# A change to a kernel

A Trainium2 kernel in raw Bass. Each change is traced through the code before it is run; then its result is given, and at the end why.

## The inputs

From the reference program:

~~~python
D_MODEL = 1024
BATCH = 1
SEQ = 256
DEPTH = 2
DEC_BATCH = 8
DEC_SEQ = 8
PAST_LEN = 1024
PAGE_SIZE = 128
D_MIX = D_MODEL
D_A = D_MIX // 2
H_A = 4
DV_A = D_A // H_A
DQK_A = DV_A // 2
D_B = D_MIX - D_A
H_B = 4
DK_B = D_B // H_B
DV_B = D_B // H_B
CONV_W = 4
CHUNK = 64
Q_BLOCK = 128
D_FF = 2816
N_EXPERTS = 8
TOP_K = 2
D_FF_E = 2816
ALPHA = (2 * DEPTH) ** 0.25
BETA_INIT = (8 * DEPTH) ** -0.25
LN_EPS = 1e-5
N_DENSE = (DEPTH + 1) // 2
N_MOE = DEPTH // 2
A_Q = 2 * H_A * DQK_A
A_K = 2 * H_A * DQK_A
A_V = H_A * DV_A
B_QKV = 3 * D_B
B_BETA = H_B
B_DECAY = H_B
B_GATE = D_B
D_IN = A_Q + A_K + A_V + B_QKV + B_BETA + B_DECAY + B_GATE
SPLIT_IDX = (A_Q, A_Q + A_K, A_Q + A_K + A_V, A_Q + A_K + A_V + B_QKV,
             A_Q + A_K + A_V + B_QKV + B_BETA, A_Q + A_K + A_V + B_QKV + B_BETA + B_DECAY)
kernel_name = 'hymba_diffattn_gdn_deepnorm_adaln_step'
~~~

The reference program's inputs, by name, type and shape:

~~~text
x_prompt: float32 [1, 256, 1024]
x_sample: float32 [8, 8, 1024]
cache_k: float32 [2, 80, 128, 4, 128]
cache_v: float32 [2, 80, 128, 4, 128]
state_conv: float32 [2, 8, 3, 1536]
state_delta: float32 [2, 8, 4, 128, 128]
page_table: int32 [8, 8]
c_prompt: float32 [1, 1024]
c_sample: float32 [8, 1024]
w_in: float32 [2, 1024, 3592]
w_out: float32 [2, 1024, 1024]
lam_params: float32 [2, 4, 64]
subln_a: float32 [2, 128]
conv_w: float32 [2, 4, 1536]
a_log: float32 [2, 4]
dt_bias: float32 [2, 4]
norm_b: float32 [2, 128]
ada_w: float32 [2, 1024, 6144]
ada_b: float32 [2, 6144]
ln1_g: float32 [2, 1024]
ln1_b: float32 [2, 1024]
ln2_g: float32 [2, 1024]
ln2_b: float32 [2, 1024]
dense_w_up: float32 [1, 1024, 5632]
dense_w_down: float32 [1, 2816, 1024]
moe_router: float32 [1, 1024, 8]
moe_router_b: float32 [1, 8]
moe_w_up: float32 [1, 8, 1024, 5632]
moe_w_down: float32 [1, 8, 2816, 1024]
~~~

## The kernel

This version passes the check below. Parts that the changes do not touch are left out, as marked.

~~~python
from contextlib import ExitStack
import math
import numpy as np
import concourse.bass as bass
from concourse import mybir
ALU = mybir.AluOpType
ACT = mybir.ActivationFunctionType
AX = mybir.AxisListType
F32 = mybir.dt.float32
I32 = mybir.dt.int32
P = 128
D = 1024
KT = D // P
SEQ = 256
NSEQ = 8
DSEQ = 8
NS = NSEQ * DSEQ
NTOK = SEQ + NS
DEPTH = 2
H = 4
DQK = 64
PAST = 1024
PAGE = 128
NPG = PAST // PAGE
NPOOL = 80
# ... lines 26 to 33 left out
NEG = -1e30
LAM_INIT = [0.8 - 0.6 * math.exp(-0.3 * l) for l in range(DEPTH)]
SLOPE = [2.0 ** (-8.0 * (h + 1) / H) for h in range(H)]
LEVELS = [1, 2, 4, 8, 16, 32, 64]
TILES = [(0, 128), (128, 128), (256, 64)]
RING = 6
CH = 256
ADA_CH = 6 * D // CH
# ... lines 42 to 48 left out
POS_WIN = [2 * ADA_CH, 2 * ADA_CH + N_WIN + N_VO + MLP_POS]
POS_VO = [p + N_WIN for p in POS_WIN]
POS_MLP = [p + N_VO for p in POS_VO]
C_ID, C_TRI, C_TRIS, C_SAME, C_LEV = 0, 128, 256, 320, 384
C_SEQM = C_LEV + 7 * 128
# ... lines 54 to 60 stand in the diff
    j, i = np.arange(P)[:, None], np.arange(P)[None, :]
    c[:, C_ID:C_ID + P] = j == i
    c[:, C_TRI:C_TRI + P] = j <= i
    js, is_ = j[:NS], i[:, :NS]
    c[:NS, C_TRIS:C_TRIS + NS] = (js <= is_) & (js // DSEQ == is_ // DSEQ)
    c[:NS, C_SAME:C_SAME + NS] = js // DSEQ == is_ // DSEQ
    for n, s in enumerate(LEVELS):
        c[:, C_LEV + n * P:C_LEV + (n + 1) * P] = (i // (2 * s) == j // (2 * s)) & (i % (2 * s) >= s) & (j % (2 * s) < s)
# ... lines 69 to 90 stand in the diff
    def __call__(self, ins):
        self.n += 1
# ... lines 93 to 96 left out
    def done(self, per, times):
        assert self.n - self.start == per, (self.n - self.start, per)
        self.extra, self.n = 0, self.start + per * times
def trunk_kernel(nc, x_p, x_s, cache_k, cache_v, st_conv, st_delta, ptab, c_p, c_s, w_in, w_out, lam_p,
# ... lines 101 to 103 left out
    with ExitStack() as ctx:
        def sb(name, shape, dt=F32):
            return ctx.enter_context(nc.sbuf_tensor(name, shape, dt))
        def sem(name):
            return ctx.enter_context(nc.semaphore(name))
        ps = ctx.enter_context(nc.psum_tensor("ps", [P, 8, 512], F32))
# ... lines 110 to 113 left out
        pA = big[:, 0:12 * NTOK].rearrange("p (f t) -> p f t", t=NTOK)
# ... lines 115 to 121 left out
        va = sb("va", [P, 3, 512])
        ring = sb("ring", [P, RING, KT * CH])
# ... lines 124 to 134 stand in the diff
        rstd = sb("rstd", [P, 2, NTOK])
        lnv = sb("lnv", [P, NTOK])
        wba = sb("wba", [P, DEPTH, KT, 8])
        wr = sb("wr", [P, KT, NE])
        small = sb("small", [P, 128])
# ... lines 140 to 143 left out
        lamc = sb("lamc", [P, DEPTH, 2])
        adt = sb("adt", [P, 2, DEPTH, H])
        brb = sb("brb", [P, NE])
        pt_sb = sb("pt_sb", [1, NSEQ * NPG], I32)
        rowb = mixT[:, :, :].rearrange("p k t -> p (k t)")[0:27, 0:3 * 512]
        tail = sb("tail", [P, 12, 27])
# ... lines 150 to 170 stand in the diff
        Gb_e, bbs, DT, LT, QK, LM, X, XT, PP, rT, rr, vn, kd, qd, oG, sG = [g4() for _ in range(16)]
        kdm = DT, LT
        off[0] = 0
        hrow = cut(3 * D).rearrange("p (a n) -> p a n", a=3)
# ... lines 175 to 178 left out
        ident = C[:, C_ID:C_ID + P]
# ... lines 180 to 183 left out
        s_pt = sem("page_table_loaded")
        s_ones = sem("ones_written")
        s_full = [sem(f"chunk_loaded_{i}") for i in range(RING)]
        s_chunk = sem("chunk_done")
        s_vecT = sem("vectors_transposed")
# ... lines 189 to 194 stand in the diff
        s_mean = sem("ln_mean")
        s_xc = sem("ln_centered")
# ... lines 197 to 231 left out
        s_qb = sem("q_blocks")
        s_kf = [sem(f"k_page_{i}") for i in range(4)]
# ... lines 234 to 240 stand in the diff
        s_sE = sem("s_exp")
# ... lines 242 to 248 stand in the diff
        s_os = sem("attn_summed")
        s_or = sem("attn_rstd")
# ... lines 251 to 280 left out
        s_mB = sem("gdn_mixed")
# ... lines 282 to 297 left out
        s_cb = sem("expert_sum_psum")
        s_fa = sem("expert_summed")
# ... lines 300 to 306 stand in the diff
        s_cd = sem("dve_chain")
        s_ca = sem("act_chain")
# ... lines 309 to 311 left out
        def full(pos, e=0):
            return s_full[pos % RING], 16 * (pos // RING + 1) + e * (16 * MLP_POS // RING)
        def chunk(pos):
            return ring[:, pos % RING, :].rearrange("p (k n) -> p k n", n=CH)
# ... lines 316 to 318 left out
        def tables(sp):
            def ld(dst, src):
                N_TAB[0] += 16
                sp.dma_start(dst, src).then_inc(s_tab, 16)
# ... lines 323 to 327 left out
            for n, v in enumerate((ln1_g, ln1_b, ln2_g, ln2_b)):
                ld(vrow[16 * n:16 * n + 16, 2, :], v.rearrange("l (f p) -> (l f) p", p=P))
            ld(vrow[0:8, 3, :], c_p.rearrange("a (f p) -> (a f) p", p=P))
            ld(vrow[8:72, 3, :], c_s.rearrange("a (f p) -> (a f) p", p=P))
            ld(xrow[:, 0:2, :], x_p[0].rearrange("(a p) n -> p a n", p=P))
# ... lines 333 to 339 stand in the diff
                ld(adt[:, 0, l, :], a_log[l:l + 1, :].to_broadcast([P, H]))
                ld(adt[:, 1, l, :], dt_bias[l:l + 1, :].to_broadcast([P, H]))
            ld(wr[:], m_r[0].rearrange("(k p) n -> p k n", p=P))
            ld(brb[:], m_rb[0:1, :].to_broadcast([P, NE]))
        N_TABLES = 16 * 26
        @block.sync
        def _(sp):
            tables(sp)
            assert N_TAB[0] == N_TABLES, N_TAB[0]
            sp.dma_start(pt_sb[:], ptab.rearrange("(o a) b -> o (a b)", o=1)).then_inc(s_pt, 16)
            def load(dst, src, pos, e=0, first=False):
                if not first:
                    sp.wait_ge(s_chunk, pos - RING + 1 + e * MLP_POS)
                sp.dma_start(dst, src).then_inc(full(pos)[0], 16)
            for c in range(RING):
                load(chunk(c), wsrc(ada_w[0], CH * c), c, first=True)
            for l in range(DEPTH):
                with sp.Fori(1 if l == 0 else 0, ADA_CH // RING) as i:
                    for c in range(RING):
                        sp.wait_ge(s_chunk, ADA_CH * l + c - RING + 1 + i * RING)
                        sp.dma_start(chunk(c), wsrc(ada_w[l], i * (RING * CH) + CH * c)).then_inc(s_full[c], 16)
            def mlp(w_up, w_dn, pos, e=0):
# ... lines 362 to 370 left out
                for p in range(pos + MLP_CH, pos + MLP_POS):
                    sp.wait_ge(s_chunk, p - RING + 1 + e * MLP_POS)
                    sp.sem_inc(full(p)[0], 16)
            for l in range(DEPTH):
                for c in range(N_WIN):
                    load(chunk(POS_WIN[l] + c), wsrc(w_in[l], WIN_COLS[c]), POS_WIN[l] + c)
                if l > 0:
                    sp.wait_ge(s_chunk, POS_VO[l - 1] + N_VO)
                sp.dma_start(rowb[0:24, :], st_conv[l].rearrange("s r n -> (s r) n")).then_inc(s_hist, 16)
                for c in range(2):
                    load(chunk(POS_VO[l] + c), wsrc(w_in[l], 1024 + CH * c), POS_VO[l] + c)
# ... lines 382 to 387 stand in the diff
                        mlp(mw_up[0, bass.ds(e, 1)].rearrange("o a b -> (o a) b"),
                            mw_dn[0, bass.ds(e, 1)].rearrange("o a b -> (o a) b"), POS_MLP[1], e)
        @block.gpsimd
        def _(pool):
            link = Chain(pool, s_cp)
            nc.gpsimd.memset(onesm[:], 1.0).then_inc(s_ones, 1)
            nc.gpsimd.memset(mean1[:], 1.0 / D).then_inc(s_ones, 1)
            nc.gpsimd.memset(cols[:, 0:1], LN_EPS).then_inc(s_ones, 1)
            nc.gpsimd.memset(cols[:, 1:2], 1e-6).then_inc(s_ones, 1)
# ... lines 397 to 402 stand in the diff
                pool.dma_start(dst, src).then_inc(s_out, 16)
            for l in range(DEPTH):
                if l > 0:
                    pool.wait_ge(s_mB, 3 * l)
                    pool.wait_ge(s_out, 16 * 8 * l)
                nc.gpsimd.memset(qbd[:], 0.0).then_inc(s_qbz, 1)
                def pages(s):
                    for p in range(NPG):
                        pg = pool.value_load(pt_sb[0:1, bass.ds(s * NPG + p, 1)], min_val=0, max_val=NPOOL - 1)
                        if p >= 4 or not isinstance(s, int) or s > 0 or l > 0:
# ... lines 413 to 425 stand in the diff
                pool.wait_ge(s_va, 2 * (l + 1))
                store(v_p[l, 0].rearrange("(a p) h d -> p a (h d)", p=P), va[:, 0:2, :])
                store(v_s[l].rearrange("s t h d -> (s t) (h d)"), va[0:NS, 2, :])
# ... lines 429 to 443 left out
            pool.wait_ge(s_out, 16 * 18)
        @block.tensor
        def _(pe):
            mm, tr = nc.tensor.matmul, nc.tensor.transpose
# ... lines 448 to 489 left out
            def expert(e, slots, rows):
# ... lines 491 to 507 left out
                for d in range(4):
                    if d >= 2:
                        pe.wait_ge(s_fr, e * 4 + d - 1)
                    for i, (f0, nf) in enumerate(DN_ROWS):
# ... lines 512 to 516 left out
                        m.then_inc(s_chunk, 1 + (MLP_POS - MLP_CH if d == 3 and i == 2 else 0))
                pe.wait_ge(s_fr, e * 4 + 4)
                for k in range(KT):
                    if k >= 2:
                        pe.wait_ge(s_fa, KT + e * KT + k - 1)
                    for s_, (r0, nr) in enumerate(rows):
                        m = mm(ps[:, 6 + k % 2, 0:NTOK], frow[0:nr, s_, k * P:(k + 1) * P], GT[0:nr, s_, :],
# ... lines 524 to 530 stand in the diff
            for k in range(KT):
                if k >= 4:
                    pe.wait_ge(s_lnin, k - 3)
                for t, (c0, nt) in enumerate(TILES):
# ... lines 535 to 553 stand in the diff
                for c in range(N_WIN):
# ... lines 555 to 557 left out
                    two_tiles(w, 2 * (c % 4), hT).then_inc(s_chunk, 1)
# ... lines 559 to 568 left out
                for c in range(2):
# ... lines 570 to 574 left out
                    m.then_inc(s_chunk, 1)
# ... lines 576 to 607 left out
                for u, (h, qt) in enumerate(units):
# ... lines 609 to 619 left out
                    for kb in range(qt + 1):
                        m = mm(ps[:, 5 + u % 2, 0:P], va[:, kb, h * P:(h + 1) * P], ptr[:, u % 2, kb * P:(kb + 1) * P],
# ... lines 622 to 682 stand in the diff
                        pe.wait_ge(s_or, H * l + h - 1)
                    mm(ps[:, h % 2, 0:NTOK], onesm[:], ctmp[:, h % 2, :], start=True, stop=True).then_inc(s_os, 1)
# ... lines 685 to 687 left out
                for T, (c0, nt) in enumerate(TILES):
# ... lines 689 to 693 left out
                    if n > 0:
                        pe.wait_ge(s_mB, n)
# ... lines 696 to 822 left out
        def _(act):
            A = nc.scalar.activation
            link = Chain(act, s_ca)
            def ln_stats(n):
# ... lines 827 to 831 left out
                A(rstd[:, 0, :], lnv[:], ACT.Exp, scale=-0.5).then_inc(s_rstd, 1)
            def ln_mod(n, l, half):
                ln_stats(n)
                for k in range(KT):
                    act.wait_ge(s_xn, 4 * n + k // 2 + 1)
                    A(hT[:, k, 0:SEQ], xc[:, k, 0:SEQ], ACT.Identity, scale=mod[:, l, 24 * half + 8 + k, 0:1],
                      bias=mod[:, l, 24 * half + k, 0:1]).then_inc(s_h, 1)
            def ln_post(n, l, half):
                ln_stats(n)
                for k in range(KT):
                    act.wait_ge(s_xn, 4 * n + k // 2 + 1)
                    c = 32 * half + 8 * l + k
                    A(xT[:, k, :], xc[:, k, :], ACT.Identity, scale=vecT[:, 2, c:c + 1],
                      bias=vecT[:, 2, c + 16:c + 17]).then_inc(s_lnin, 1)
            def rinv(out, psum, scale, bias, last):
                act.wait_ge(*last)
# ... lines 848 to 860 stand in the diff
                act.wait_ge(s_lam, 3 * l + 1)
                A(lamw[:, 2:4], lamw[:, 0:2], ACT.Exp).then_inc(s_lam, 1)
                ln_mod(4 * l, l, 0)
                for c in range(N_WIN):
                    act.wait_ge(s_chunk, POS_WIN[l] + c + 1)
# ... lines 866 to 869 left out
                    elif c < 10:
                        f = 2 * (c - 4)
                        A(pB[:, f:f + 2, 3:3 + SEQ], ps[:, b:b + 2, 0:SEQ], ACT.Copy)
                        A(pBs[:, f:f + 2, :, 3:11], ps[:, b:b + 2, SEQ:NTOK].rearrange("p a (s r) -> p a s r", r=8),
                          ACT.Copy).then_inc(s_pev, 1)
                    else:
                        f = 8 + 2 * (c - 10)
                        A(pA[:, f:f + 2, :], ps[:, b:b + 2, 0:NTOK], ACT.Silu).then_inc(s_pev, 1)
                act.wait_ge(s_histT, l + 1)
                act.wait_ge(s_pev, N_WIN * (l + 1))
                A(pBs[:, :, :, 0:3], ps[:, 7, 0:288].rearrange("p (f s r) -> p f s r", f=12, r=3), ACT.Copy).then_inc(s_histc, 1)
                A(tail[:, :, 0:3], pB[:, :, SEQ:SEQ + 3], ACT.Copy)
                A(tail[:, :, 3:27].rearrange("p f (s r) -> p f s r", r=3), pBs[:, :, :, 8:11], ACT.Copy).then_inc(s_tail, 1)
# ... lines 883 to 901 left out
                A(small[:, 36:48].rearrange("p (t e) -> p t e", e=4), small[:, 0:24].rearrange("p (t e) -> p t e", e=8)[:, :, 0:4], ACT.Exp, scale=-1.0).then_inc(s_bta, 1)
                for u in range(8):
# ... lines 904 to 906 left out
                    for m_ in range(2):
                        m = A(scb[:, u % 2, 512 * m_:512 * m_ + nk], scb[:, u % 2, 512 * m_:512 * m_ + nk], ACT.Exp,
                              bias=small[:, 100 + 4 * (u % 2) + m_:101 + 4 * (u % 2) + m_],
                              accum_out=small[:, 102 + 4 * (u % 2) + m_:103 + 4 * (u % 2) + m_])
# ... lines 911 to 916 left out
                    A(ptr[:, u % 2, 0:nk], ps[:, 4, 0:nk], ACT.Copy).then_inc(s_pTc, 1)
# ... lines 918 to 965 stand in the diff
                        if h >= 2:
                            act.wait_ge(s_os, H * l + h - 1)
                        A(ctmp[:, h % 2, :], oA[:, h, :], ACT.Square).then_inc(s_oq, 1)
# ... lines 969 to 974 left out
                for T, (c0, nt) in enumerate(TILES):
# ... lines 976 to 982 left out
                    A(small[0:nt, 120:124], small[0:nt, 120:124], ACT.Exp).then_inc(s_gE, 1)
# ... lines 984 to 1040 left out
        def _(dve):
# ... lines 1042 to 1057 left out
            def ln_mod(n, l, half):
# ... lines 1059 to 1061 left out
                V.tensor_tensor(seqs(hT[:, :, SEQ:]), seqs(hT[:, :, SEQ:]), per_seq(l, 24 * half, 8), ALU.add).then_inc(s_hs, 1)
                V.tensor_scalar(xT[:], xT[:], ALPHA, None, ALU.mult).then_inc(s_xa, 1)
            def residual(src, k0, l, half):
# ... lines 1065 to 1071 left out
                V.tensor_tensor(xT[:, k0:k0 + 2, SEQ:], xT[:, k0:k0 + 2, SEQ:], ctmp[:, :, 0:NS], ALU.add).then_inc(s_lnin, 2)
            for k in range(KT):
                dve.wait_ge(s_xt, k + 1)
                V.tensor_copy(xT[:, k, :], ps[:, 1 + k % 4, 0:NTOK]).then_inc(s_lnin, 1)
            dve.wait_ge(s_vec, 3)
# ... lines 1077 to 1086 stand in the diff
                    f = 24 * half + 8
                    V.tensor_scalar(mod[:, l, f:f + 8, :], mod[:, l, f:f + 8, :], 1.0, None, ALU.add).then_inc(s_mod, 1)
            for l in range(DEPTH):
                for a in range(2):
                    link(V.tensor_tensor(ctmp[:, 0, 0:64], lamb[:, l, 128 * a:128 * a + 64], lamb[:, l, 128 * a + 64:128 * a + 128], ALU.mult))
                    m = V.tensor_reduce(lamw[:, a:a + 1], ctmp[:, 0, 0:64], AX.X, ALU.add)
                    if a == 0:
                        link(m)
                m.then_inc(s_lam, 1)
# ... lines 1096 to 1103 stand in the diff
                ln_mod(4 * l, l, 0)
                dve.wait_ge(s_ba, l + 1)
                link(V.tensor_copy(small[:, 0:16], ps[:, 6, 0:16]))
                V.tensor_copy(small[0:NS, 16:24], ps[0:NS, 6, 16:24]).then_inc(s_bae, 1)
# ... lines 1108 to 1115 left out
                for c in range(2):
                    dve.wait_ge(s_chunk, POS_VO[l] + c + 1)
# ... lines 1118 to 1158 left out
                def p_max(uu):
# ... lines 1160 to 1168 left out
                    V.tensor_reduce(small[:, 100 + 4 * (uu % 2):102 + 4 * (uu % 2)],
                                    scb[:, uu % 2, 0:1024].rearrange("p (a n) -> p a n", a=2)[:, :, 0:nk],
                                    AX.X, ALU.max, negate=True).then_inc(s_pM, 1)
                def p_probs(uu):
# ... lines 1173 to 1179 left out
                    V.scalar_tensor_tensor(out=p1, in0=p2, scalar=small[:, b + 1:b + 2], in1=p1, op0=ALU.mult, op1=ALU.add).then_inc(s_pA, 1)
                p_max(0)
                for uu in range(8):
# ... lines 1183 to 1231 stand in the diff
                    V.scalar_tensor_tensor(out=mixT[:, h, :], in0=oA[:, h, :], scalar=lamw[:, 5:6], in1=rstd[:, h % 2, :],
                                           op0=ALU.mult, op1=ALU.mult).then_inc(s_mA, 1)
                dve.wait_ge(s_mA, H * (l + 1))
                if l > 0:
                    dve.wait_ge(s_out, 16 * 8 * l)
# ... lines 1237 to 1414 left out
~~~

## The check

Each version is built for the chip and then run in the instruction-level simulator with its race detector on. The run must end, and the outputs must be finite and agree with the reference within bounds. A version can fail by a data race, a semaphore race, a deadlock, NaN or inf, wrong values, a read of memory that it has not written, or a refusal by the build. The simulator fills memory that was never written with NaN and refuses most reads of bytes that still belong to an earlier tile.

## Change 1, to the kernel above

~~~diff
--- before.py
+++ after.py
@@ -54,7 +54,10 @@
 C_LOW = C_SEQM + 8
 C_ROW = C_LOW + 64
 C_IOTA = C_ROW + 3
-NC = C_IOTA + NTOK
+C_GRP = C_IOTA + NTOK
+C_PAIR = C_GRP + 9
+NC = C_PAIR + 2 * NSEQ // 2 * DSEQ
+NPAIR = NSEQ // 2
 CLASSES = [(128, [(0, 128)]), (224, [(0, 128), (128, 96)]), (NTOK, TILES)]
 def constant_tables():
     c = np.zeros((P, NC), np.float32)
@@ -69,22 +72,27 @@
     c[:NS, C_SEQM:C_SEQM + 8] = np.arange(NS)[:, None] // DSEQ == np.arange(8)[None, :]
     e, f = np.arange(8)[:, None], np.arange(8)[None, :]
     c[:, C_LOW:C_LOW + 64] = (f < e).astype(np.float32).reshape(1, 64)
-    row = np.arange(64)
-    c[:64, C_ROW] = [SLOPE[r // 16] for r in row]
-    c[:64, C_ROW + 1] = (row // 8) % 2 == 0
-    c[:64, C_ROW + 2] = (row // 8) % 2 == 1
+    row = np.arange(P)
+    rh, ra, rm, rt = row // 32, (row // 16) % 2, (row // 8) % 2, row % 8
+    c[:, C_ROW] = [SLOPE[h] for h in rh]
+    c[:, C_ROW + 1] = rm == 0
+    c[:, C_ROW + 2] = rm == 1
+    c[:, C_GRP:C_GRP + 9] = (row % 32)[:, None] == np.arange(9)[None, :]
+    for a in range(2):
+        c[:, C_PAIR + 32 * a:C_PAIR + 32 * (a + 1)] = (ra == a)[:, None] & ((8 * rh + rt)[:, None] == np.arange(32)[None, :])
     c[:, C_IOTA:C_IOTA + NTOK] = np.arange(1, NTOK + 1)[None, :]
     dp = np.full((P, 2, SEQ), NEG, np.float32)
     for qt in range(2):
         q, k = qt * P + np.arange(P)[:, None], np.arange(SEQ)[None, :]
         dp[:, qt] = np.where(q >= k, k - q, NEG)
-    t = (row % 8)[:, None]
-    ds = (np.arange(PAST)[None, :] - (PAST + t)).astype(np.float32)
-    dn = np.full((64, NSEQ, NS), NEG, np.float32)
-    for s in range(NSEQ):
-        for u in range(DSEQ):
-            dn[:, s, s * DSEQ + u] = np.where(u <= t[:, 0], u - t[:, 0], NEG)
-    return c, dp.reshape(P, 2 * SEQ), ds, dn.reshape(64, NSEQ * NS)
+    ds = (np.arange(PAST)[None, :] - (PAST + rt[:, None])).astype(np.float32)
+    dn = np.full((P, NPAIR, NS), NEG, np.float32)
+    for i in range(NPAIR):
+        for u in range(NS):
+            seen = (2 * i + ra == u // DSEQ) & (u % DSEQ <= rt)
+            dn[:, i, u] = np.where(seen, u % DSEQ - rt, NEG)
+    return c, dp.reshape(P, 2 * SEQ), ds, dn.reshape(P, NPAIR * NS)
+REGION = 12512
 class Chain:
     def __init__(self, eng, sem):
         self.eng, self.sem, self.n, self.extra, self.start = eng, sem, 0, 0, 0
@@ -124,11 +132,11 @@
         mod = sb("mod", [P, DEPTH, 48, 9])
         vrow = sb("vrow", [P, 4, P])
         vecT = sb("vecT", [P, 3, P])
-        siluC = sb("siluC", [P, KT, 9])
+        siluC = sb("siluC", [P, KT, 32])
         C = sb("C", [P, NC])
         dP = sb("dP", [P, 2, SEQ])
-        dS = sb("dS", [64, PAST])
-        dN = sb("dN", [64, NSEQ, NS])
+        dS = sb("dS", [P, PAST])
+        dN = sb("dN", [P, NPAIR, NS])
         onesm = sb("onesm", [P, P])
         mean1 = sb("mean1", [P, P])
         cols = sb("cols", [P, 4])
@@ -150,21 +158,21 @@
         kst = sb("kst", [P, 3, 512])
         ctmp = sb("ctmp", [P, 2, NTOK])
         Sp = sb("Sp", [P, H, P])
-        region = sb("region", [P, 12512])
+        region = sb("region", [P, REGION])
         off = [0]
         def cut(n):
             off[0] += n
-            assert off[0] <= 12512, off[0]
+            assert off[0] <= REGION, off[0]
             return region[:, off[0] - n:off[0]]
         vring = cut(8 * 512).rearrange("p (a n) -> p a n", a=8)
         kring = cut(4 * 512).rearrange("p (a n) -> p a n", a=4)
         ktb = cut(2 * 512).rearrange("p (a n) -> p a n", a=2)
         scb = cut(2 * (PAST + NS)).rearrange("p (a n) -> p a n", a=2)
-        ptb = cut(9 * 64).rearrange("p (a n) -> p a n", a=9)
-        atb = cut(9 * 32).rearrange("p (a n) -> p a n", a=9)
-        qbd = cut(2 * 256).rearrange("p (a h n) -> p a h n", a=2, h=H)
+        ptb = cut(9 * P).rearrange("p (a n) -> p a n", a=9)
+        qbd = cut(2 * H * 32).rearrange("p (a h n) -> p a h n", a=2, h=H)
+        ob = cut(2 * P).rearrange("p (a n) -> p a n", a=2)
         oA = cut(H * NTOK).rearrange("p (h t) -> p h t", h=H)
-        ptr = cut(2 * 256).rearrange("p (a n) -> p a n", a=2)
+        ptr = ptb[:, 0:4, :].rearrange("p a n -> p (a n)").rearrange("p (a n) -> p a n", a=2)
         off[0] = 0
         Ss = cut(NSEQ * H * P).rearrange("p (s h v) -> p s h v", s=NSEQ, h=H)
         g4 = lambda: cut(512)
@@ -189,6 +197,8 @@
         s_vec = sem("vectors_copied")
         s_xt = sem("x_transposed")
         s_silc = sem("silu_c")
+        s_adE = sem("mod_rows")
+        s_adT = sem("mod_turned")
         s_modev = sem("mod_copied")
         s_mod = sem("mod_ready")
         s_lnin = sem("ln_input")
@@ -234,7 +244,6 @@
         s_vf = [sem(f"v_page_{i}") for i in range(8)]
         s_kt = sem("k_page_transposed")
         s_ktA = sem("k_page_copied_act")
-        s_ktD = sem("k_page_copied_dve")
         s_kmm = sem("k_page_scored")
         s_sS = sem("s_scores")
         s_sM = sem("s_max")
@@ -242,7 +251,10 @@
         s_sP = sem("s_probs")
         s_sT = sem("s_probsT_psum")
         s_sTc = sem("s_probsT")
-        s_sA = sem("s_probs_diff")
+        s_sTd = sem("s_probsT_last")
+        s_vd = sem("v_page_used")
+        s_ob = sem("s_pv_rows")
+        s_oT = sem("s_pv_turned")
         s_sV = sem("s_pv")
         s_sO = sem("s_out")
         s_oq = sem("attn_squared")
@@ -300,7 +312,6 @@
         s_sil = sem("gate_silu")
         s_ff = sem("ff_ready")
         s_turn = sem("values_begun")
-        s_vturn = sem("v_pages_begun")
         s_yT = sem("y_rows_psum")
         s_y = sem("y_rows")
         s_out = sem("outputs_stored")
@@ -333,7 +344,7 @@
             ld(xrow[0:NS, 2, :], x_s.rearrange("s t n -> (s t) n"))
             ld(dP[:], t_dp.rearrange("p (a n) -> p a n", a=2))
             ld(dS[:], t_ds)
-            ld(dN[:], t_dn.rearrange("p (a n) -> p a n", a=NSEQ))
+            ld(dN[:], t_dn.rearrange("p (a n) -> p a n", a=NPAIR))
             for l in range(DEPTH):
                 ld(wba[:, l, :, :], w_in[l][:, 3072:3080].rearrange("(k p) n -> p k n", p=P))
                 ld(lamb[:, l, :], lam_p[l:l + 1].rearrange("o a b -> o (a b)").to_broadcast([P, 256]))
@@ -382,6 +393,21 @@
                 for c in range(4):
                     load(chunk(POS_VO[l] + 2 + c), wsrc(w_out[l], CH * c), POS_VO[l] + 2 + c)
                 if l == 0:
+                    sp.wait_ge(s_pt, 16)
+                else:
+                    sp.wait_ge(s_mB, 3 * l)
+                    sp.wait_ge(s_out, 16 * 8 * l)
+                def v_pages(s):
+                    for p in range(NPG):
+                        pg = sp.value_load(pt_sb[0:1, bass.ds(s * NPG + p, 1)], min_val=0, max_val=NPOOL - 1)
+                        if l or not isinstance(s, int):
+                            sp.wait_ge(s_vd, 64 * l + s * NPG + p - 7)
+                        sp.dma_start(vring[:, p, :], cache_v[l, bass.ds(pg, 1)].rearrange("o k h d -> (o k) (h d)")
+                                     ).then_inc(s_vf[p], 16)
+                v_pages(0)
+                with sp.Fori(1, NSEQ) as s:
+                    v_pages(s)
+                if l == 0:
                     mlp(dw_up[0], dw_dn[0], POS_MLP[0])
                 else:
                     with sp.Fori(0, NE) as e:
@@ -397,6 +423,7 @@
             nc.gpsimd.memset(cols[:, 2:3], -0.5 * math.log(P)).then_inc(s_ones, 1)
             nc.gpsimd.memset(cols[:, 3:4], 1.0).then_inc(s_ones, 1)
             nc.gpsimd.memset(small[:], 0.0).then_inc(s_ones, 1)
+            nc.gpsimd.memset(siluC[:], 0.0).then_inc(s_ones, 1)
             pool.wait_ge(s_pt, 16)
             n_out = 0
             def store(dst, src):
@@ -413,13 +440,6 @@
                             pool.wait_ge(s_kt, 64 * l + s * NPG + p - 3)
                         pool.dma_start(kring[:, p % 4, :], cache_k[l, bass.ds(pg, 1)].rearrange("o k h d -> (o k) (h d)")
                                        ).then_inc(s_kf[p % 4], 16)
-                    if not isinstance(s, int) or s > 0 or l > 0:
-                        pool.wait_ge(s_sV, 8 * l + s)
-                    pool.sem_inc(s_vturn, 1)
-                    for p in range(NPG):
-                        pg = pool.value_load(pt_sb[0:1, bass.ds(s * NPG + p, 1)], min_val=0, max_val=NPOOL - 1)
-                        pool.dma_start(vring[:, p, :], cache_v[l, bass.ds(pg, 1)].rearrange("o k h d -> (o k) (h d)")
-                                       ).then_inc(s_vf[p], 16)
                 pages(0)
                 with pool.Fori(1, NSEQ) as s:
                     pages(s)
@@ -524,7 +544,7 @@
                                start=(s_ == 0), stop=(s_ == len(rows) - 1))
                     m.then_inc(s_cb, 1)
             pe.wait_ge(s_tab, N_TABLES)
-            pe.wait_ge(s_ones, 7)
+            pe.wait_ge(s_ones, 8)
             for b, n in enumerate((100, 96, 64, 72)):
                 m = tr(ps[:, 0, b * P:b * P + n], vrow[0:n, b, :], ident[0:n, 0:n])
             m.then_inc(s_vecT, 1)
@@ -535,19 +555,31 @@
                     m = tr(ps[:, 1 + k % 4, c0:c0 + nt], xrow[0:nt, t, k * P:(k + 1) * P], ident[0:nt, 0:nt])
                 m.then_inc(s_xt, 1)
             pe.wait_ge(s_silc, 1)
+            def turn_mod(c, n):
+                pe.wait_ge(s_adE, n + 1)
+                if not (isinstance(n, int) and n < 2):
+                    pe.wait_ge(s_modev, n - 1)
+                for o in range(2):
+                    m = mm(ps[:, 5 * (c % 2), 16 * o:16 * o + 9], kst[:, c % 2, o * P:(o + 1) * P], C[:, C_GRP:C_GRP + 9],
+                           start=True, stop=True)
+                m.then_inc(s_adT, 1)
             def ada(i):
                 for c in range(RING):
+                    n = i * RING + c
                     pe.wait_ge(s_full[c], 16 + 16 * i)
                     if c >= 2 or not isinstance(i, int):
-                        pe.wait_ge(s_modev, c - 1 + i * RING)
-                    for o in range(2):
-                        for k in range(KT):
-                            m = mm(ps[:, 6 + c % 2, 16 * o:16 * o + 9], chunk(c)[:, k, o * P:(o + 1) * P],
-                                   siluC[:, k, :], start=(k == 0), stop=(k == KT - 1))
+                        pe.wait_ge(s_adE, n - 1)
+                    for k in range(KT):
+                        g = 32 * (k % 4)
+                        m = mm(ps[g:g + 32, 6 + c % 2, 0:CH], siluC[:, k, :], chunk(c)[:, k, :], start=(k < 4), stop=(k >= 4))
                     m.then_inc(s_chunk, 1)
+                    if c >= 1 or not isinstance(i, int):
+                        turn_mod((c - 1) % RING, n - 1)
             ada(0)
             with pe.Fori(1, DEPTH * ADA_CH // RING) as i:
                 ada(i)
+            turn_mod(RING - 1, DEPTH * ADA_CH - 1)
+            pe.wait_ge(s_modev, DEPTH * ADA_CH)
             for l in range(DEPTH):
                 ln(4 * l)
                 h_ready(2 * l)
@@ -622,61 +654,73 @@
                                start=(kb == 0), stop=(kb == qt))
                     m.then_inc(s_pV, 1)
                 pe.wait_ge(s_pO, 8 * (l + 1))
-                def seq_scores(s, a):
-                    base = 64 * l + s * NPG
-                    pe.wait_ge(s_qb, 8 * l + s + 1)
-                    def turn(p):
-                        pe.wait_ge(s_kf[p % 4], 16 * (16 * l + 2 * s + p // 4 + 1))
-                        cnt = 32 * l + s * 4 + p // 2
-                        if isinstance(cnt, int) and cnt == 0:
-                            pass
-                        else:
-                            pe.wait_ge(s_ktA if p % 2 == 0 else s_ktD, cnt)
+                def pair_scores(i):
+                    g = NPAIR * l + i
+                    early = l == 0 and isinstance(i, int) and i == 0
+                    def turn(n):
+                        pe.wait_ge(s_kf[n % 4], 16 * (4 * g + n // 4 + 1))
+                        if not (early and n < 2):
+                            pe.wait_ge(s_ktA, 16 * g + n - 1)
                         for h in range(H):
-                            m = tr(ps[:, p % 2, h * P:(h + 1) * P], kring[:, p % 4, h * P:(h + 1) * P], ident)
+                            m = tr(ps[:, n % 2, h * P:(h + 1) * P], kring[:, n % 4, h * P:(h + 1) * P], ident)
                         m.then_inc(s_kt, 1)
                     turn(0)
-                    for p in range(NPG):
-                        if p + 1 < NPG:
-                            turn(p + 1)
-                        pe.wait_ge(s_ktA if p % 2 == 0 else s_ktD, 32 * l + s * 4 + p // 2 + 1)
-                        if p == 0:
-                            pe.wait_ge(s_sM, 8 * l + s) if a else (pe.wait_ge(s_sM, 8 * l + s) if l or not isinstance(s, int) else None)
+                    for n in range(2 * NPG):
+                        a, p = n // NPG, n % NPG
+                        if n + 1 < 2 * NPG:
+                            turn(n + 1)
+                        if n == 0:
+                            pe.wait_ge(s_qb, g + 1)
+                            if not early:
+                                pe.wait_ge(s_sM, g)
+                        pe.wait_ge(s_ktA, 16 * g + n + 1)
                         for h in range(H):
-                            m = mm(ps[0:64, 2 + p // 4, (p % 4) * P:(p % 4 + 1) * P], qbd[:, a, h, :], ktb[:, p % 2, h * P:(h + 1) * P],
-                                   start=(h == 0), stop=(h == H - 1))
+                            m = mm(ps[32 * h:32 * h + 32, 2 + p // 4, (p % 4) * P:(p % 4 + 1) * P], qbd[:, a, h, :],
+                                   ktb[:, n % 2, h * P:(h + 1) * P], start=(a == 0 and p % 4 == 0), stop=(a == 1 and p % 4 == 3))
                         m.then_inc(s_kmm, 1)
-                    for h in range(H):
-                        m = mm(ps[0:64, 4, 0:NS], qbd[:, a, h, :], pA[:, 4 + h, SEQ:NTOK], start=(h == 0), stop=(h == H - 1))
+                    for a in range(2):
+                        for h in range(H):
+                            m = mm(ps[32 * h:32 * h + 32, 4, 0:NS], qbd[:, a, h, :], pA[:, 4 + h, SEQ:NTOK], start=(a == 0), stop=(a == 1))
                     m.then_inc(s_sS, 1)
-                def seq_values(s, a):
-                    pe.wait_ge(s_sP, 8 * l + s + 1)
-                    if a or l or not isinstance(s, int):
-                        pe.wait_ge(s_sTc, 8 * l + s)
+                def pair_values(i):
+                    g = NPAIR * l + i
+                    early = l == 0 and isinstance(i, int) and i == 0
+                    pe.wait_ge(s_sP, g + 1)
+                    if not early:
+                        pe.wait_ge(s_sTc, g)
+                        pe.wait_ge(s_sTd, g)
                     pe.sem_inc(s_turn, 1)
                     for p in range(NPG):
-                        tr(ps[:, 5, p * 64:(p + 1) * 64], scb[0:64, a, p * P:(p + 1) * P], ident[0:64, 0:64])
-                    tr(ps[0:64, 6, 0:64], scb[0:64, a, PAST:PAST + NS], ident[0:64, 0:64]).then_inc(s_sT, 1)
-                    pe.wait_ge(s_sA, 8 * l + s + 1)
-                    if a or l or not isinstance(s, int):
-                        pe.wait_ge(s_sO, 8 * l + s)
-                    for h in range(H):
+                        tr(ps[:, 5 + p // 4, (p % 4) * P:(p % 4 + 1) * P], scb[:, 0, p * P:(p + 1) * P], ident)
+                    tr(ps[0:64, 4, P:2 * P], scb[:, 0, PAST:PAST + NS], ident).then_inc(s_sT, 1)
+                    pe.wait_ge(s_sTc, g + 1)
+                    pe.wait_ge(s_sTd, g + 1)
+                    for a in range(2):
+                        if not early:
+                            pe.wait_ge(s_ob, 2 * g + a - 1)
+                        out = lambda h: ps[32 * h:32 * h + 32, 7, a * P:(a + 1) * P]
                         for p in range(NPG):
-                            if h == 0:
-                                pe.wait_ge(s_vf[p], 16 * (8 * l + s + 1))
-                            mm(ps[:, 7, h * 8:h * 8 + 8], vring[:, p, h * P:(h + 1) * P], atb[:, p, h * 8:h * 8 + 8],
-                               start=(p == 0), stop=False)
-                        m = mm(ps[:, 7, h * 8:h * 8 + 8], va[0:NS, 2, h * P:(h + 1) * P], atb[0:NS, 8, h * 8:h * 8 + 8],
-                               start=False, stop=True)
-                    m.then_inc(s_sV, 1)
+                            pe.wait_ge(s_vf[p], 16 * (2 * g + a + 1))
+                            for h in range(H):
+                                m = mm(out(h), ptb[:, p, 32 * h:32 * h + 32], vring[:, p, h * P:(h + 1) * P], start=(p == 0), stop=False)
+                            m.then_inc(s_vd, 1)
+                        for h in range(H):
+                            m = mm(out(h), ptb[0:NS, 8, 32 * h:32 * h + 32], va[0:NS, 2, h * P:(h + 1) * P], start=False, stop=True)
+                        m.then_inc(s_sV, 1)
+                    for a in range(2):
+                        pe.wait_ge(s_ob, 2 * g + a + 1)
+                        if not early:
+                            pe.wait_ge(s_sO, 2 * g + a - 1)
+                        mm(ps[:, 7, 2 * P + 32 * a:2 * P + 32 * (a + 1)], ob[:, a, :], C[:, C_PAIR + 32 * a:C_PAIR + 32 * (a + 1)],
+                           start=True, stop=True).then_inc(s_oT, 1)
                 def pair(i):
-                    seq_scores(2 * i, 0)
-                    seq_scores(2 * i + 1, 1)
-                    seq_values(2 * i, 0)
-                    seq_values(2 * i + 1, 1)
+                    pair_scores(i + 1)
+                    pair_values(i)
+                pair_scores(0)
                 pair(0)
-                with pe.Fori(1, NSEQ // 2) as i:
+                with pe.Fori(1, NPAIR - 1) as i:
                     pair(i)
+                pair_values(NPAIR - 1)
                 for h in range(H):
                     pe.wait_ge(s_oq, H * l + h + 1)
                     if h >= 2:
@@ -848,13 +892,23 @@
                 link(A(lnv[:, 0:psum.shape[-1]], psum, ACT.Ln, scale=scale, bias=cols[:, 1:2]))
                 return A(out, lnv[:, 0:psum.shape[-1]], ACT.Exp, scale=-0.5, **({"bias": bias} if bias is not None else {}))
             act.wait_ge(s_vecT, 1)
-            act.wait_ge(s_ones, 7)
+            act.wait_ge(s_ones, 8)
             cps = ps[:, 0, 3 * P:3 * P + 72]
             A(vecT[:, 0, 0:100], ps[:, 0, 0:100], ACT.Copy).then_inc(s_vec, 1)
             A(vecT[:, 1, 0:96], ps[:, 0, P:P + 96], ACT.Copy).then_inc(s_vec, 1)
             A(vecT[:, 2, 0:64], ps[:, 0, 2 * P:2 * P + 64], ACT.Copy).then_inc(s_vec, 1)
             link(A(siluC[:, :, 0:1], cps[:, 0:8].rearrange("p (k o) -> p k o", o=1), ACT.Silu))
             A(siluC[:, :, 1:9], cps[:, 8:72].rearrange("p (s k) -> p k s", k=8), ACT.Silu).then_inc(s_silc, 1)
+            def mod_rows(i):
+                for c in range(RING):
+                    n = i * RING + c
+                    act.wait_ge(s_chunk, n + 1)
+                    if c >= 2 or not isinstance(i, int):
+                        act.wait_ge(s_adT, n - 1)
+                    A(kst[:, c % 2, 0:CH], ps[:, 6 + c % 2, 0:CH], ACT.Copy).then_inc(s_adE, 1)
+            mod_rows(0)
+            with act.Fori(1, DEPTH * ADA_CH // RING) as i:
+                mod_rows(i)
             for l in range(DEPTH):
                 act.wait_ge(s_mod, 2 * (l + 1))
                 act.wait_ge(s_vec, 3)
@@ -918,48 +972,55 @@
                     act.wait_ge(s_pV, 8 * l + u + 1)
                     A(oA[:, h, qt * P:(qt + 1) * P], ps[:, 5 + u % 2, 0:P], ACT.Copy).then_inc(s_pO, 1)
                 act.wait_ge(s_qbz, l + 1)
-                def seq_q(s, a):
-                    if l or not isinstance(s, int):
-                        act.wait_ge(s_sS, 8 * l + s - 1)
-                    for h in range(H):
+                def pair_q(i):
+                    if l or not (isinstance(i, int) and i == 0):
+                        act.wait_ge(s_sS, NPAIR * l + i)
+                    for a in range(2):
                         for m_ in range(2):
                             r = slice(64 * m_, 64 * m_ + 64)
-                            m = A(qbd[r, a, h, 16 * h + 8 * m_:16 * h + 8 * m_ + 8], pA[r, h, bass.ds(SEQ + s * DSEQ, DSEQ)], ACT.Copy)
+                            m = A(qbd[r, a, :, 16 * a + 8 * m_:16 * a + 8 * m_ + 8],
+                                  pA[r, 0:H, bass.ds(SEQ + a * DSEQ + i * (2 * DSEQ), DSEQ)], ACT.Copy)
                     m.then_inc(s_qb, 1)
-                def seq_k(s):
-                    for p in range(0, NPG, 2):
-                        act.wait_ge(s_kt, 64 * l + s * NPG + p + 1)
-                        if p >= 2 or l or not isinstance(s, int):
-                            act.wait_ge(s_kmm, 64 * l + s * NPG + p - 1)
-                        elif s:
-                            act.wait_ge(s_kmm, s * NPG + p - 1)
-                        A(ktb[:, p % 2, :], ps[:, p % 2, :], ACT.Copy).then_inc(s_ktA, 1)
-                def seq_exp(s, a):
-                    act.wait_ge(s_sM, 8 * l + s + 1)
-                    A(scb[0:64, a, :], scb[0:64, a, :], ACT.Exp, bias=small[0:64, 108 + a:109 + a],
-                      accum_out=small[0:64, 110 + a:111 + a]).then_inc(s_sE, 1)
-                def seq_out(s, a):
-                    act.wait_ge(s_sT, 8 * l + s + 1)
-                    if a or l or not isinstance(s, int):
-                        act.wait_ge(s_sA, 8 * l + s)
-                    A(ptb[:, 0:8, :], ps[:, 5, :].rearrange("p (a n) -> p a n", a=8), ACT.Copy)
-                    A(ptb[0:64, 8, :], ps[0:64, 6, 0:64], ACT.Copy).then_inc(s_sTc, 1)
-                    act.wait_ge(s_sV, 8 * l + s + 1)
-                    A(oA[:, :, bass.ds(SEQ + s * DSEQ, DSEQ)], ps[:, 7, 0:32].rearrange("p (h t) -> p h t", h=H),
-                      ACT.Copy).then_inc(s_sO, 1)
+                def pair_k(i, ns):
+                    g = NPAIR * l + i
+                    for n in ns:
+                        act.wait_ge(s_kt, 16 * g + n + 1)
+                        if not (l == 0 and isinstance(i, int) and i == 0 and n < 2):
+                            act.wait_ge(s_kmm, 16 * g + n - 1)
+                        A(ktb[:, n % 2, :], ps[:, n % 2, :], ACT.Copy).then_inc(s_ktA, 1)
+                def pair_exp(i):
+                    act.wait_ge(s_sM, NPAIR * l + i + 1)
+                    A(scb[:, 0, :], scb[:, 0, :], ACT.Exp, bias=small[:, 108:109], accum_out=small[:, 110:111]).then_inc(s_sE, 1)
+                def pair_out(i):
+                    g = NPAIR * l + i
+                    act.wait_ge(s_sT, g + 1)
+                    if l or not (isinstance(i, int) and i == 0):
+                        act.wait_ge(s_sV, 2 * g)
+                    A(ptb[:, 0:4, :], ps[:, 5, :].rearrange("p (a n) -> p a n", a=4), ACT.Copy)
+                    A(ptb[0:64, 8, :], ps[0:64, 4, P:2 * P], ACT.Copy).then_inc(s_sTc, 1)
+                    for a in range(2):
+                        act.wait_ge(s_sV, 2 * g + a + 1)
+                        if l or not (isinstance(i, int) and i == 0):
+                            act.wait_ge(s_oT, 2 * g + a - 1)
+                        A(ob[:, a, :], ps[:, 7, a * P:(a + 1) * P], ACT.Copy).then_inc(s_ob, 1)
+                    for a in range(2):
+                        act.wait_ge(s_oT, 2 * g + a + 1)
+                        A(oA[:, :, bass.ds(SEQ + a * DSEQ + i * (2 * DSEQ), DSEQ)],
+                          ps[:, 7, 2 * P + 32 * a:2 * P + 32 * (a + 1)].rearrange("p (h t) -> p h t", h=H), ACT.Copy).then_inc(s_sO, 1)
                 def pair(i):
-                    seq_q(2 * i, 0)
-                    seq_q(2 * i + 1, 1)
-                    seq_k(2 * i)
-                    seq_exp(2 * i, 0)
-                    seq_k(2 * i + 1)
-                    seq_out(2 * i, 0)
-                    seq_exp(2 * i + 1, 1)
-                    seq_out(2 * i + 1, 1)
+                    pair_q(i + 1)
+                    pair_k(i + 1, range(0, 3))
+                    pair_exp(i)
+                    pair_k(i + 1, range(3, 2 * NPG))
+                    pair_out(i)
+                pair_q(0)
+                pair_k(0, range(2 * NPG))
                 pair(0)
-                with act.Fori(1, NSEQ // 2) as i:
+                with act.Fori(1, NPAIR - 1) as i:
                     pair(i)
-                act.wait_ge(s_sO, 8 * (l + 1))
+                pair_exp(NPAIR - 1)
+                pair_out(NPAIR - 1)
+                act.wait_ge(s_sO, NSEQ * (l + 1))
                 act.wait_ge(s_l2d, 8 * (l + 1))
                 for h in range(H + 1):
                     if h < H:
@@ -1077,10 +1138,10 @@
             for l in range(DEPTH):
                 with dve.Fori(0, ADA_CH // RING) as i:
                     for c in range(RING):
-                        dve.wait_ge(s_chunk, ADA_CH * l + c + 1 + i * RING)
+                        dve.wait_ge(s_adT, ADA_CH * l + c + 1 + i * RING)
                         b = vecT[:, 0, bass.ds(48 * l + 2 * c + i * (2 * RING), 2)].rearrange("p (a o) -> p a o", o=1)
                         V.tensor_tensor(mod[:, l, bass.ds(2 * c + i * (2 * RING), 2), :],
-                                        ps[:, 6 + c % 2, 0:32].rearrange("p (a n) -> p a n", a=2)[:, :, 0:9],
+                                        ps[:, 5 * (c % 2), 0:32].rearrange("p (a n) -> p a n", a=2)[:, :, 0:9],
                                         b.to_broadcast([P, 2, 9]), ALU.add).then_inc(s_modev, 1)
                 dve.wait_ge(s_modev, ADA_CH * (l + 1))
                 for half in range(2):
@@ -1096,8 +1157,8 @@
                 dve.wait_ge(s_lam, 3 * l + 2)
                 link(V.tensor_tensor(lamw[:, 4:5], lamw[:, 3:4], lamw[:, 2:3], ALU.subtract))
                 link(V.tensor_scalar(lamc[:, l, 0:1], lamw[:, 4:5], -LAM_INIT[l], None, ALU.add))
-                link(V.scalar_tensor_tensor(out=lamc[0:64, l, 1:2], in0=C[0:64, C_ROW + 2:C_ROW + 3], scalar=lamc[0:64, l, 0:1],
-                                            in1=C[0:64, C_ROW + 1:C_ROW + 2], op0=ALU.mult, op1=ALU.add))
+                link(V.scalar_tensor_tensor(out=lamc[:, l, 1:2], in0=C[:, C_ROW + 2:C_ROW + 3], scalar=lamc[:, l, 0:1],
+                                            in1=C[:, C_ROW + 1:C_ROW + 2], op0=ALU.mult, op1=ALU.add))
                 V.tensor_scalar(lamw[:, 5:6], vecT[:, 0, 96 + l:97 + l], 1.0 - LAM_INIT[l], None, ALU.mult).then_inc(s_lam, 1)
                 dve.wait_ge(s_lam, 3 * l + 3)
                 dve.wait_ge(s_mod, 2 * (l + 1))
@@ -1183,49 +1244,29 @@
                     if uu + 1 < 8:
                         p_max(uu + 1)
                     p_probs(uu)
-                def seq_k(s):
-                    for p in range(1, NPG, 2):
-                        dve.wait_ge(s_kt, 64 * l + s * NPG + p + 1)
-                        if p >= 3 or l or not isinstance(s, int) or s:
-                            dve.wait_ge(s_kmm, 64 * l + s * NPG + p - 1)
-                        V.tensor_copy(ktb[:, p % 2, :], ps[:, p % 2, :]).then_inc(s_ktD, 1)
-                def seq_max(s, a):
-                    dve.wait_ge(s_sS, 8 * l + s + 1)
-                    if l or not isinstance(s, int):
-                        dve.wait_ge(s_sT, 8 * l + s - 1)
-                    V.scalar_tensor_tensor(out=scb[0:64, a, 0:PAST], in0=dS[:], scalar=C[0:64, C_ROW:C_ROW + 1],
-                                           in1=ps[0:64, 2:4, :].rearrange("p a n -> p (a n)"), op0=ALU.mult, op1=ALU.add)
-                    link(V.scalar_tensor_tensor(out=scb[0:64, a, PAST:PAST + NS], in0=dN[:, bass.ds(s, 1), :].rearrange("p o n -> p (o n)"),
-                                                scalar=C[0:64, C_ROW:C_ROW + 1], in1=ps[0:64, 4, 0:NS], op0=ALU.mult, op1=ALU.add))
-                    V.tensor_reduce(small[0:64, 108 + a:109 + a], scb[0:64, a, :], AX.X, ALU.max, negate=True).then_inc(s_sM, 1)
-                def seq_probs(s, a):
-                    dve.wait_ge(s_sE, 8 * l + s + 1)
-                    link(V.reciprocal(small[0:64, 110 + a:111 + a], small[0:64, 110 + a:111 + a]))
-                    V.tensor_scalar(scb[0:64, a, :], scb[0:64, a, :], small[0:64, 110 + a:111 + a], lamc[0:64, l, 1:2],
-                                    ALU.mult, ALU.mult).then_inc(s_sP, 1)
-                def seq_diff(s):
-                    dve.wait_ge(s_sTc, 8 * l + s + 1)
-                    if not (isinstance(s, int) and s == 0) or l:
-                        dve.wait_ge(s_sV, 8 * l + s)
-                    v = ptb[:, 0:8, :].rearrange("p a (h m t) -> p (a h) m t", m=2, t=8)
-                    link(V.tensor_tensor(atb[:, 0:8, :].rearrange("p a (h t) -> p (a h) t", t=8), v[:, :, 0, :], v[:, :, 1, :], ALU.add))
-                    w = ptb[0:64, 8, :].rearrange("p (h m t) -> p h m t", m=2, t=8)
-                    V.tensor_tensor(atb[0:64, 8, :].rearrange("p (h t) -> p h t", t=8), w[:, :, 0, :], w[:, :, 1, :], ALU.add).then_inc(s_sA, 1)
-                DVE_PAIR = 6
                 def pair(i):
-                    seq_k(2 * i)
-                    seq_max(2 * i, 0)
-                    seq_probs(2 * i, 0)
-                    seq_k(2 * i + 1)
-                    seq_max(2 * i + 1, 1)
-                    seq_diff(2 * i)
-                    seq_probs(2 * i + 1, 1)
-                    seq_diff(2 * i + 1)
+                    g = NPAIR * l + i
+                    dve.wait_ge(s_sS, g + 1)
+                    if l or not (isinstance(i, int) and i == 0):
+                        dve.wait_ge(s_sT, g)
+                    V.scalar_tensor_tensor(out=scb[:, 0, 0:PAST], in0=dS[:], scalar=C[:, C_ROW:C_ROW + 1],
+                                           in1=ps[:, 2:4, :].rearrange("p a n -> p (a n)"), op0=ALU.mult, op1=ALU.add)
+                    link(V.scalar_tensor_tensor(out=scb[:, 0, PAST:PAST + NS], in0=dN[:, bass.ds(i, 1), :].rearrange("p o n -> p (o n)"),
+                                                scalar=C[:, C_ROW:C_ROW + 1], in1=ps[:, 4, 0:NS], op0=ALU.mult, op1=ALU.add))
+                    V.tensor_reduce(small[:, 108:109], scb[:, 0, :], AX.X, ALU.max, negate=True).then_inc(s_sM, 1)
+                    dve.wait_ge(s_sE, g + 1)
+                    link(V.reciprocal(small[:, 110:111], small[:, 110:111]))
+                    V.tensor_scalar(scb[:, 0, :], scb[:, 0, :], small[:, 110:111], lamc[:, l, 1:2], ALU.mult, ALU.mult).then_inc(s_sP, 1)
+                    dve.wait_ge(s_sT, g + 1)
+                    if l or not (isinstance(i, int) and i == 0):
+                        dve.wait_ge(s_sV, 2 * g)
+                    V.tensor_copy(ptb[:, 4:8, :], ps[:, 6, :].rearrange("p (a n) -> p a n", a=4)).then_inc(s_sTd, 1)
+                DVE_PAIR = 2
                 pair(0)
-                with dve.Fori(1, NSEQ // 2) as i:
+                with dve.Fori(1, NPAIR) as i:
                     link.loop(i - 1, DVE_PAIR)
                     pair(i)
-                link.done(DVE_PAIR, NSEQ // 2 - 1)
+                link.done(DVE_PAIR, NPAIR - 1)
                 dve.wait_ge(s_out, 16 * (8 * l + 6))
                 for h in range(H):
                     dve.wait_ge(s_or, H * l + h + 1)
~~~

### Trace

1. The hunks, in order.
- Constants: `C_GRP` (9 columns) and `C_PAIR` (64) are added; `dS`, `dN` and the slope columns grow to 128 rows laid out as head, sequence, map, token.
- Buffers: `siluC` widens to 32; `ptb` 9×128, `qbd` 2×4×32, new `ob`; `ptr` aliases `ptb[:, 0:4]`; `atb` goes.
- Semaphores: `s_adE`, `s_adT`, `s_sTd`, `s_vd`, `s_ob`, `s_oT` are added; `s_ktD`, `s_sA`, `s_vturn` go.
- SP takes over the V page loads. Pool gains a `siluC` memset (`s_ones` 8) and loses the V block with its `s_sV` wait.
- PE: `ada` writes quadrants of banks 6/7, `turn_mod` banks 0/5; `pair_scores` and `pair_values` use banks 0–7.
- ACT: `mod_rows` through `kst`; `pair_q`, `pair_k`, `pair_exp`, `pair_out`.
- DVE: reads banks 0/5 on `s_adT`; `lamc` on 128 rows; new `pair` with `DVE_PAIR = 2`.

2. Space. The cuts are 4096+2048+1024+2176+1152+256+256+1280 = 12288 ≤ 12512. `siluC` adds 736 bytes per partition, `C` adds 292, `dN` drops 1024. The net growth is 4 bytes.

3. Modulation values. Pool zeroes `siluC`; ACT waits `s_ones` 8 before writing columns 0..8, so columns 9..31 are written zeros. Matmul k goes to partitions 32·(k%4), with `start=(k < 4)`: each quadrant gets k, then k+4. The Trainium skill (PSUM — Partial Sum Buffer) states that a first matmul clears bits only in the quadrants it writes, so the four groups stay independent. `C_GRP` picks `row % 32 == j` and sums the four partial sums. Starts 0/32/64/96 match column tiles. `kst[:, c % 2, 0:CH]` is written by `mod_rows` before `turn_mod` reads it.

4. Modulation counts, n = 0..47. PE chunk n waits `s_adE` n−1 (copy n−2, same bank). ACT copy n waits `s_chunk` n+1 and `s_adT` n−1 (`kst` slot free). `turn_mod` n waits `s_adE` n+1 and `s_modev` n−1. For n=2: `s_modev` 1 is DVE's read of bank 0 for n=0. For n=47 the trailing call brings `s_adT` to 48, and `pe.wait_ge(s_modev, 48)` precedes `ln`. Could bank 0 still be under the vector copies? PE has waited `s_silc`, the last ACT read of it. No cycle appears, since every wait points to a lower n or an earlier stage.

5. V pages on SP. They follow the load at `POS_VO[l] + 5`, which waits `s_chunk` ≥ `POS_VO[l]`, independent of attention. `s_vd` rises once per page: s=1, p=0 waits 1 (sequence 0, page 0); s=7, p=7 waits 56 (sequence 6, page 7); l=1, s=0, p=0 waits 57 (sequence 7, page 0). PE waits `s_vf[p]` ≥ 16·(2g+a+1), with one DMA in flight per semaphore. At l=1 the `s_mB` and `s_out` waits match Pool's. Pool lines 429 to 443, after the removed `s_sV` wait, are left out.

6. K pages. The old count 16l+2s+p//4+1 with s=2i+a equals 4g+n//4+1. `s_kt` still rises 64 per layer, so Pool's wait 64l+8s+p−3 holds. `turn(n)` waits `s_ktA` 16g+n−1, the copy out of the same bank; ACT's copy n waits `s_kmm` 16g+n−1, freeing `ktb[:, n % 2]`.

7. Deadlock in the pair pipeline? ACT's `pair_k(1, range(0, 3))` at n=2 waits `s_kmm` 17. PE's matmul there waits `s_sM` 1, which DVE gives after `s_sS` 1 with no need of `pair_exp`. Then the exp runs, DVE gives `s_sP` 1, PE finishes scores(1) and enters values(0). In the last trip values(3) needs only `pair_exp(3)` and `pair_out(3)`. DVE has two `link` calls per pair, agreeing with `DVE_PAIR = 2`. Progress is assured.

8. Score values. In banks 2 and 3, `start` is set at a=0, p=0 and p=4 per quadrant; p=1..3 and 5..7 overwrite cleared columns; a=1 adds. `qbd[:, a, h, :]` is nonzero only in columns 16a..16a+15, after Pool's memset, so each row sees only its own keys. For the values, `C_PAIR` keeps rows with `ra == a` and adds both maps, already signed by `lamc`. `dN` masks the other sequences. The arithmetic is consistent.

9. Aliases. `ptr` is last read by PE before `s_pV`; ACT waits all eight `s_pV` before `pair_out` writes `ptb[:, 0:4]`. DVE rewrites `scb[:, 0]` after `s_sT` g. Banks 5 and 6 are rewritten after `s_sTc` g and `s_sTd` g. Each of these has its wait.

10. Bank 7 in `pair_values(0)`, l=0, `early` true. PE writes a=0 into columns 0..127 on all four quadrants and raises `s_sV` to 1. ACT waits `s_sV` 1 and runs `A(ob[:, a, :], ps[:, 7, a * P:(a + 1) * P], ACT.Copy)` on 128 partitions. Does PE hold its a=1 matmuls into columns 128..255 until that copy ends? The only candidate is `pe.wait_ge(s_ob, 2 * g + a - 1)`, skipped when `early`. The remaining wait, `s_vf[p]` ≥ 32, follows `s_vd`, a PE event. For g=1, a=1 the wait is `s_ob` 2, the previous pair's copy; this pair's a=0 copy is count 3. Nothing orders the write stream with the read. The same page warns that a TensorE write and a ScalarE read on one bank and quadrant collide even at disjoint columns. The removed code wrote all of a sequence's bank 7 output after `s_sO`, with no reader active.

11. Bank 7 again. The first `s_oT` matmul (columns 256..287) waits `s_ob` 2g+1 while ACT may be copying columns 128..255 for a=1. The second (288..319) waits `s_ob` 2g+2 and `s_sO` 2g, while ACT reads 256..287 after `s_oT` 2g+1. Both pairs are unordered on one bank.

12. Bank 4. ACT reads `ps[0:64, 4, P:2 * P]` after `s_sT` g+1. DVE, after the same count and its bank 6 copy, starts the next pair and reads `ps[:, 4, 0:NS]` without waiting `s_sTc`. Two engines read quadrants 0 and 1 unordered, which that page also counts as a collision. PE's writes to bank 4 are covered by `s_sM`, `s_sP` and `s_sTc`.

13. Weighing. Counts, progress, initialisation and values close. The bytes in steps 10 to 12 are disjoint, so a pass is possible only if conflicts are judged by address; the check names bank conflicts. In the first pair of layer 0, step 12's read pair can come first but depends on timing. Step 10's missing order holds on every schedule and ranks highest. The forecast is a PSUM bank conflict reported as a data race, most likely on bank 7 between PE and ACT.

Verdict before the run: it fails with a data race (chance of passing: 27 in 100).

### Result

The version failed with a data race.

~~~text
PsumBankConflict: PSUM bank conflict (core 0): DVE READ(ps) and the earlier Activation READ(ps) both use PSUM bank 4, partitions 0-31, and nothing orders them: the earlier instruction is Activation instruction #204 and engine DVE is only synchronized with Activation instructions through #202.
Prior Instruction I-9573 : ACT Activation out=[dt.float32@region_set+10368:[[12512, 64], [1, 128]]] in=[dt.float32@ps_set+2176:[[4096, 64], [1, 128]], 0, 1, 0] func=ActivationFunctionType.Copy  update:S[s_probsT]++1
Current Instruction I-11786 : DVE TensorScalarPtr out=[dt.float32@region_set+8192:[[12512, 128], [1, 64]]] in=[dt.float32@dN_set:R[DVE_tmp_11791][[256, 128], [1, 64]], dt.float32@C_set+1352:[[1748, 128], [1, 1]], dt.float32@ps_set+2048:[[4096, 128], [1, 64]]] op0=AluOpType.mult reverse0=False op1=AluOpType.add reverse1=False apply_transpose=False is_tensor_scalar_addr=False is_scalar_tensor_tensor=True is_tensor_tensor_scan=False negate_second_output=False  update:S[dve_chain]++1
~~~

## Trying a fix

Step 12 found it: Activation #204 reads bank 4 at `ps_set+2176` and the next pair's DVE read at `ps_set+2048` lacks `s_sTc`; DVE knows Activation only through #202. Steps 10 and 11 found the same slip on bank 7; its PE writes need the preceding ACT copies.

~~~diff
--- before.py
+++ after.py
@@ -697,6 +697,8 @@
                     pe.wait_ge(s_sTd, g + 1)
                     for a in range(2):
-                        if not early:
-                            pe.wait_ge(s_ob, 2 * g + a - 1)
+                        if a:
+                            pe.wait_ge(s_ob, 2 * g + 1)
+                        elif not early:
+                            pe.wait_ge(s_sO, 2 * g)
                         out = lambda h: ps[32 * h:32 * h + 32, 7, a * P:(a + 1) * P]
                         for p in range(NPG):
@@ -709,7 +711,7 @@
                         m.then_inc(s_sV, 1)
                     for a in range(2):
-                        pe.wait_ge(s_ob, 2 * g + a + 1)
-                        if not early:
-                            pe.wait_ge(s_sO, 2 * g + a - 1)
+                        pe.wait_ge(s_ob, 2 * g + 2)
+                        if a or not early:
+                            pe.wait_ge(s_sO, 2 * g + a)
                         mm(ps[:, 7, 2 * P + 32 * a:2 * P + 32 * (a + 1)], ob[:, a, :], C[:, C_PAIR + 32 * a:C_PAIR + 32 * (a + 1)],
                            start=True, stop=True).then_inc(s_oT, 1)
@@ -1250,4 +1252,5 @@
                     if l or not (isinstance(i, int) and i == 0):
                         dve.wait_ge(s_sT, g)
+                        dve.wait_ge(s_sTc, g)
                     V.scalar_tensor_tensor(out=scb[:, 0, 0:PAST], in0=dS[:], scalar=C[:, C_ROW:C_ROW + 1],
                                            in1=ps[:, 2:4, :].rearrange("p a n -> p (a n)"), op0=ALU.mult, op1=ALU.add)
~~~

DVE now follows ACT's bank 4 copy, and each PE write stream on bank 7 follows the last ACT read there. ACT raises `s_sTc` g, `s_ob` 2g+1 and 2g+2, and `s_sO` 2g+1 without needing the event that waits for them, so no cycle appears. The DVE link count stays two. The remaining risk is a fault in left-out consumers of the changed buffers, or in wrong values, that the early stop hid. Chance of passing: 80 in 100.

The patched version passed the check.

The pass bears out the added `s_sTc` wait, which orders the two bank 4 reads and cures the reported fault. The bank 7 waits answer steps 10 and 11, except that the `s_sO` 2g waits before the a=0 value stream and before the first `s_oT` matmul add no order: ACT raises `s_sTc` g+1, already awaited there, only after those copies. No run tested the bank 7 waits alone, and the patched version was not run on a chip. They give up the overlap of PE's second value stream with ACT's first copy. Banks 5 and 6, free after `s_sTc` and `s_sTd`, were another place for that output.

## Why change 1 failed

The rule is in the Trainium skill (PSUM — Partial Sum Buffer): two engines need an order on one bank and quadrant, even for reads of disjoint columns. In the original kernel the copy of the last transpose read bank 6, which left DVE the only reader of bank 4 in this stage.

By that page, overlapping reads on a chip raise `PSUM_COLLISION` and mostly return wrong data (not run).

The trace in hindsight. The forecast rested on bank 7, which the message does not name; step 12 held the reported pair but was ranked second.

Step 13 is false in "depends on timing": DVE's `pair` had no wait on `s_sTc`, so the order was missing on every schedule. It is also false in "most likely on bank 7 between PE and ACT": the report is bank 4, DVE against ACT. DVE's read follows its `s_sTd` copy with `s_sS` 2 already met, while PE's a=1 writes come only after `s_sTc`, `s_sTd` and 36 a=0 matmuls.

Step 13 is false too in "the check names bank conflicts": the check as printed lists data races and other failures, and no bank conflict.

Steps 10 and 11 describe real missing orders. The patched version mends them together with step 12, so no run shows them failing. The first result settles that conflicts between two engines in PSUM are judged by bank and quadrant, not address. Step 5 left unprinted Pool lines open; the patched version passed with them unchanged.

To carry over. When a change packs a new result into free columns of a PSUM bank, list every engine that touches that bank and quadrant, readers of the next pipeline trip included, and for each pair of accesses by two engines find an order, by a direct wait or through a chain of waits. Rank such unordered pairs by which is reached first, not by whether one of the two writes, since a missing order between two engines on one PSUM bank and quadrant is reported for two reads as well.
